# A change to a kernel

A Trainium2 kernel in Tile. Each change is traced through the code before it is run; then its result is given, and at the end why.

## The inputs

From the reference program:

~~~python
D_MODEL = 1024
BATCH = 1
SEQ = 512
DEPTH = 2
N_META = 16
CHUNK = 64
EPS = 1e-6
HG_HEADS = 4
HG_DIM = 128
HG_WIDTH = HG_HEADS * HG_DIM
RET_HEADS = 4
RET_DK = 32
RET_DV = 64
RET_QK_WIDTH = RET_HEADS * RET_DK
RET_V_WIDTH = RET_HEADS * RET_DV
ROPE_BASE = 10000.0
LRU_WIDTH = 256
LRU_BLOCKS = 4
LRU_BLOCK = LRU_WIDTH // LRU_BLOCKS
LRU_CONV = 4
LRU_C = 8.0
D_MIX = HG_WIDTH + RET_V_WIDTH + LRU_WIDTH
IN_SIZES = (HG_WIDTH, HG_WIDTH, HG_WIDTH, HG_WIDTH,
            RET_QK_WIDTH, RET_QK_WIDTH, RET_V_WIDTH, RET_V_WIDTH,
            LRU_WIDTH, LRU_WIDTH)
IN_COLS = sum(IN_SIZES)
IN_SPLITS = tuple(int(s) for s in np.cumsum(IN_SIZES)[:-1])
D_FF = 2816
FFN_CONV = 3
N_MIXERS = 2
N_ATTN_LAYERS = (DEPTH + 1) // 2
N_GMLP_LAYERS = DEPTH // 2
DIFF_HEADS = 8
DIFF_HEAD_DIM = D_MODEL // DIFF_HEADS // 2
DIFF_V_DIM = 2 * DIFF_HEAD_DIM
DIFF_QK_WIDTH = DIFF_HEADS * 2 * DIFF_HEAD_DIM
DIFF_V_WIDTH = DIFF_HEADS * DIFF_V_DIM
Q_BLOCK = 128
GMLP_GROUPS = 8
def setup_inputs(seed=0):
    out = dict(first_inputs(seed))
    for name, value in second_inputs(seed + 1).items():
        if name != "x":
            out[name + "_2"] = value
    return out
def setup_inputs(seed=0):
    import zlib
    import numpy as np
    out = dict(_drawn_inputs(seed))
    spreads = {}
    factors = {'lru_gate_a_b': 6.231, 'lru_gate_i_b': 4.59}
    for name, (base, spread) in spreads.items():
        noise = np.random.default_rng([zlib.crc32(name.encode()), seed]).standard_normal(out[name].shape)
        drawn = base * np.exp(spread * noise) if base else spread * noise
        out[name] = __import__('jax').numpy.asarray(drawn.astype(out[name].dtype))
    for name, factor in factors.items():
        out[name] = (out[name] * factor).astype(out[name].dtype)
    return out
~~~

## The kernel

This version passes the check below. Parts that the changes do not touch are left out, as marked.

~~~python
import math
from contextlib import ExitStack
import numpy as np
import concourse.bass as bass
import concourse.tile as tile
from concourse import mybir
F32 = mybir.dt.float32
F32R = mybir.dt.float32r
AF = mybir.ActivationFunctionType
ALU = mybir.AluOpType
AX = mybir.AxisListType
PSUM = bass.MemoryType.PSUM
P = 128
D = 1024
KD = D // P
T1 = 528
T2 = 512
NMETA = 16
FF = 2816
KF = FF // P
DEPTH = 2
EPS = 1e-6
LNEPS = 1e-5
FGROUPS = ((0, 6), (6, 14), (14, 22))
LEVELS = (32, 16, 8, 4, 2, 1)
TP = 576
LAM0 = 0.8 - 0.6 * math.exp(-0.3 * 0)
TABLES = {
# ... lines 29 to 32 left out
def _w1_order():
    order = []
    for h in range(4):
        order += [("f", h, 4 + h), ("q", h, h), ("v", h, 8 + h)]
    order += [("lx", 0, 22), ("lx", 1, 23), ("rq", 0, 16), ("rk", 0, 17), ("rv", 0, 18), ("rv", 1, 19)]
    order += [("hg", h, 12 + h) for h in range(4)]
    order += [("ly", 0, 24), ("ly", 1, 25), ("rg", 0, 20), ("rg", 1, 21)]
    return order
W1_ORDER = _w1_order()
_COLS = {}
# ... lines 43 to 57 left out
NCOLS = _layout_cols()
class WStream:
    RAW = 3
    SPLIT = 4
    HALF = 4 * P
    def __init__(self, nc, pool):
        self.nc, self.pool = nc, pool
        self.items, self.halves = [], []
        self.raw, self.sp = {}, {}
        self.n_dma = self.n_split = self.i = 0
    def add(self, key, ap):
        n = ap.shape[1]
        for a in range(0, n, self.HALF):
            self.halves.append((len(self.items), a, min(n, a + self.HALF)))
        self.items.append((key, ap, len(self.halves)))
    def _dma(self, upto):
        while self.n_dma < min(upto, len(self.items)):
            ap = self.items[self.n_dma][1]
            t = self.pool.tile([P, 2 * self.HALF], F32, tag="raw", name="wraw", bufs=self.RAW)
            self.nc.sync.dma_start(t[:, 0:ap.shape[1]], ap)
            self.raw[self.n_dma] = t
            self.n_dma += 1
    def prime(self):
        self._dma(self.RAW)
    def _split(self, upto):
        while self.n_split < min(upto, len(self.halves)):
            u, a, b = self.halves[self.n_split]
            self._dma(u + self.RAW)
            t, n = self.raw[u], b - a
            hi = self.pool.tile([P, self.HALF], F32R, tag="hi", name="whi", bufs=self.SPLIT)
            lo = self.pool.tile([P, self.HALF], F32R, tag="lo", name="wlo", bufs=self.SPLIT)
            self.nc.scalar.activation(out=hi[:, 0:n], in_=t[:, a:b], func=AF.Copy)
            self.nc.vector.tensor_tensor(lo[:, 0:n], t[:, a:b], hi[:, 0:n].bitcast(F32), ALU.subtract)
            self.sp[self.n_split] = (hi, lo, n // P)
            self.n_split += 1
    def get(self, key):
        u = self.halves[self.i][0]
        k, _, end = self.items[u]
        assert k == key, (k, key)
        while self.i < end:
            i = self.i
            self.i += 1
            self._split(i + self.SPLIT - 1)
            yield self.sp.pop(i)
class Model:
    def __init__(self, tc, io, stop=None):
        assert set(self.MERGE) == set(range(KD))
        self.tc, self.nc, self.io, self.stop = tc, tc.nc, io, stop
        self.pending_norm = None
        self.budget = 0.0
        self.table, self.table_load, self.table_users = None, None, []
    def col(self, name, j=0):
        c, n = _COLS[name]
        assert j < n
        return self.cols[:, c + j:c + j + 1]
    def tt(self, out, a, b, op):
        self.nc.vector.tensor_tensor(out, a, b, op)
    def ts(self, out, a, s1, op0, s2=None, op1=None):
        if op1 is None:
            self.nc.vector.tensor_scalar(out=out, in0=a, scalar1=s1, scalar2=None, op0=op0)
        else:
            self.nc.vector.tensor_scalar(out=out, in0=a, scalar1=s1, scalar2=s2, op0=op0, op1=op1)
    def stt(self, out, a, s, b, op0, op1):
        self.nc.vector.scalar_tensor_tensor(out=out, in0=a, scalar=s, in1=b, op0=op0, op1=op1)
    def after(self, later, earlier):
        self.tc.add_manual_dep(
            later.ins, earlier.ins.name,
            mybir.DependencyInfo(mybir.DependencyClass.NoSync, mybir.DependencyReason.DATA), reason="activation tables")
    def act(self, out, a, f, **k):
        want = TABLES.get(f)
        if want is not None and want != self.table:
            load = self.nc.scalar.preload_act_table_set(want)
            for i in self.table_users:
                self.after(load, i)
            self.table, self.table_load, self.table_users = want, load, []
        i = self.nc.scalar.activation(out=out, in_=a, func=f, **k)
        if want is not None:
            self.after(i, self.table_load)
            self.table_users.append(i)
    def mm(self, out, lhsT, rhs, start=True, stop=True, **k):
        self.nc.tensor.matmul(out, lhsT, rhs, start=start, stop=stop, **k)
    def split_scaled(self, src, gcol, hi, lo):
        self.act(hi, src, AF.Copy, scale=gcol)
        self.stt(lo, src, gcol, hi.bitcast(F32), ALU.mult, ALU.subtract)
    def split(self, src, hi, lo):
        self.act(hi, src, AF.Copy)
        self.tt(lo, src, hi.bitcast(F32), ALU.subtract)
    def unit(self, key, x):
        ps = self.new_g()
        parts = self.parts(ps)
        k, last = 0, self.ws.items[self.ws.halves[self.ws.i][0]][1].shape[1] // P - 1
        for hi, lo, n in self.ws.get(key):
            for j in range(n):
                wh, wl = hi[:, j * P:(j + 1) * P], lo[:, j * P:(j + 1) * P]
                xh, xl = x(k)
                for ww, xx, a, b in ((wh, xh, k == 0, False), (wh, xl, False, False), (wl, xh, False, k == last)):
                    for o, c in parts:
                        self.mm(o, ww, xx[:, c], start=a, stop=b)
                k += 1
            if self.budget and k <= last:
                self.advance(self.budget)
        if self.pending_norm is not None:
            f, self.pending_norm = self.pending_norm, None
            f()
        return ps
    def new_g(self):
        if self.T == T1:
            return self.psum.tile([P, 2, 512], F32, tag="g", name="g", bufs=2)
        return self.psum.tile([P, 512], F32, tag="g", name="g", bufs=4)
    def new_s(self):
        return self.psum.tile([P, 512], F32, tag="s", name="s", bufs=4)
    def hv(self, k):
        return self.h[k][:, T1 - self.T:T1]
    def parts(self, ps):
        if self.T == T1:
            return [(ps[:, 0, 0:264], slice(0, 264)), (ps[:, 1, 0:264], slice(264, 528))]
        return [(ps[:, :], slice(0, 512))]
    def pv(self, ps):
        if self.T == T1:
            return ps[:, :, 0:264]
        return ps[:, :]
    def tv(self, t, n0=0):
        v = t[:, n0:n0 + self.T]
        if self.T == T1:
            return v.rearrange("p (a b) -> p a b", a=2)
        return v
    def xg(self, k):
        return self.xhi[k], self.xlo[k]
    def prep(self, k, gname):
        T = self.T
        self.split_scaled(self.hv(k), self.col(gname, k), self.xhi[k][:, 0:T], self.xlo[k][:, 0:T])
        sq = self.np.tile([P, T1], F32, tag="sq", name="sq", bufs=1)
        if k == 0:
            self.act(self.ssq[:, 0:T], self.hv(k), AF.Square)
        else:
            self.act(sq[:, 0:T], self.hv(k), AF.Square)
            self.tt(self.ssq[:, 0:T], self.ssq[:, 0:T], sq[:, 0:T], ALU.add)
    def finish_norm(self):
        T = self.T
        if T == T1:
            pss = [self.new_s(), self.new_s()]
            parts = [(pss[0][:, 0:264], slice(0, 264)), (pss[1][:, 0:264], slice(264, 528))]
        else:
            pss = [self.new_s()]
            parts = [(pss[0][:, 0:512], slice(0, 512))]
        for o, c in parts:
            self.mm(o, self.ones_d, self.ssq[:, c])
        self.rsqrt_parts(self.rstd, parts, self.eps, EPS)
    def rsqrt_parts(self, out, parts, epscol, eps):
        n = max(c.stop for _, c in parts)
        w = self.np.tile([P, T1], F32, tag="nw", name="nw", bufs=1)
        x = self.np.tile([P, T1], F32, tag="nx", name="nx", bufs=1)
        for o, c in parts:
            self.act(out[:, c], o, AF.Ln, bias=epscol)
            self.ts(x[:, c], o, eps, ALU.add, -0.5, ALU.mult)
        self.act(out[:, 0:n], out[:, 0:n], AF.Exp, scale=-0.5)
        self.tt(w[:, 0:n], out[:, 0:n], out[:, 0:n], ALU.mult)
        self.tt(w[:, 0:n], w[:, 0:n], x[:, 0:n], ALU.mult)
        self.stt(out[:, 0:n], w[:, 0:n], 1.5, out[:, 0:n], ALU.add, ALU.mult)
    def units(self):
        io = self.io
        ws = self.ws
# ... lines 220 to 225 left out
        for l in range(DEPTH):
            self.ffn_units((1, l, 1), io["w2a_up"][l], io["w2a_down"][l])
            if l == 0:
                for h in range(8):
                    for n, kind in enumerate("qkv"):
                        ws.add((1, l, kind, h), io["wa_in"][n * 8 + h])
# ... lines 232 to 243 left out
    def ffn_seq(self):
        seq = []
        for gi, (a, b) in enumerate(FGROUPS):
            for n, f in enumerate(range(a, b)):
                seq.append(("up", f))
                if gi and n == 1:
                    seq.append(("down", gi - 1))
        seq.append(("down", len(FGROUPS) - 1))
        return seq
    def ffn_units(self, key, up, down):
        ws = self.ws
        for what, n in self.ffn_seq():
            if what == "up":
                ws.add(key + ("gate", n), up[n])
                ws.add(key + ("val", n), up[KF + n])
            else:
                a, b = FGROUPS[n]
                for m in range(KD):
                    ws.add(key + ("down", n, m), down[m][:, a * P:b * P])
    def run(self):
        tc, nc, io = self.tc, self.nc, self.io
        with ExitStack() as ctx:
            cp = ctx.enter_context(tc.tile_pool(name="const", bufs=1))
            hp = ctx.enter_context(tc.tile_pool(name="h", bufs=1))
            wp = ctx.enter_context(tc.tile_pool(name="w", bufs=1))
            self.np = ctx.enter_context(tc.tile_pool(name="norm", bufs=1))
            self.h = [hp.tile([P, T1], F32, name=f"h{k}") for k in range(KD)]
            self.xhi = [hp.tile([P, T1], F32R, name=f"xhi{k}") for k in range(KD)]
            self.xlo = [hp.tile([P, T1], F32R, name=f"xlo{k}") for k in range(KD)]
            self.ssq = hp.tile([P, T1], F32, name="ssq")
            self.rstd = hp.tile([P, T1], F32, name="rstd")
            self.cols = cp.tile([P, NCOLS], F32, name="cols")
            self.eps = cp.tile([P, 1], F32, name="eps")
            self.lneps = cp.tile([P, 1], F32, name="lneps")
            self.ones_d = cp.tile([P, P], F32, name="ones_d")
            self.ones_h = cp.tile([P, P], F32, name="ones_h")
            self.ones_b = cp.tile([P, P], F32, name="ones_b")
            self.ident = cp.tile([P, P], F32, name="ident")
            self.perm = cp.tile([P, P], F32, name="perm")
            self.tri = cp.tile([P, P], F32, name="tri")
            self.neg = cp.tile([P, P], F32, name="neg")
# ... lines 285 to 299 left out
            with tc.tile_pool(name="ps1", bufs=1, space=PSUM, reuse_waits="tile") as self.psum:
# ... lines 301 to 304 left out
            with tc.tile_pool(name="ps2", bufs=1, space=PSUM, reuse_waits="tile") as self.psum:
                self.block2()
    def dump(self):
        for k in range(KD):
            self.nc.sync.dma_start(self.io["dbg"][k][:, 0:self.T], self.hv(k))
    def phase(self, n):
        if self.stop == n:
            self.dump()
            return True
        return False
# ... lines 315 to 317 left out
        self.pending_norm = self.finish_norm
# ... lines 319 to 333 left out
    def ffn1(self, l):
        tc, nc = self.tc, self.nc
        nextg = f"norm_mix_g{l + 1}" if l + 1 < DEPTH else None
        with tc.tile_pool(name="ffn1", bufs=1, reuse_waits="tile") as fp:
            u = {}
            for kind in ("gate", "val"):
                for b in range(2):
                    u[kind, b] = fp.tile([P, 2 + T1], F32, name=f"u{kind}{b}")
                    nc.gpsimd.memset(u[kind, b][:, 0:2], 0.0)
            ghi, glo = {}, {}
            def conv(kind, f, ps):
                t = u[kind, f % 2]
                j = f + (KF if kind == "val" else 0)
                self.tt(self.tv(t, 2), self.pv(ps), self.tv(self.rstd), ALU.mult)
                y = fp.tile([P, T1], F32, tag="y" + kind, name="y", bufs=2)
                cw = f"ffn_conv_w{l}"
                self.act(y, t[:, 2:2 + T1], AF.Identity, scale=self.col(cw, 2 * 44 + j), bias=self.col(f"ffn_conv_b{l}", j))
                self.stt(y, t[:, 1:1 + T1], self.col(cw, 44 + j), y, ALU.mult, ALU.add)
                self.stt(y, t[:, 0:T1], self.col(cw, j), y, ALU.mult, ALU.add)
                return y
            for what, n in self.ffn_seq():
                if what == "up":
# ... lines 356 to 359 left out
                    ghi[n] = fp.tile([P, T1], F32R, tag="ghi", name="ghi", bufs=10)
                    glo[n] = fp.tile([P, T1], F32R, tag="glo", name="glo", bufs=10)
# ... lines 362 to 374 left out
    def prep_final(self, k):
        sq = self.np.tile([P, T1], F32, tag="sq", name="sq", bufs=1)
        if k == 0:
            self.act(self.ssq, self.h[k], AF.Square)
        else:
            self.act(sq, self.h[k], AF.Square)
            self.tt(self.ssq, self.ssq, sq, ALU.add)
    def block2(self):
        ps = self.new_s()
# ... lines 384 to 388 left out
        self.pending_norm = self.finish_norm
# ... lines 390 to 401 left out
    def ffn2(self, l, which, nextg):
        tc, nc = self.tc, self.nc
        key = (1, l, which)
        with tc.tile_pool(name="ffn2", bufs=1, reuse_waits="tile") as fp:
            ghi, glo = {}, {}
            for what, n in self.ffn_seq():
                if what == "up":
                    ps = self.unit(key + ("gate", n), self.xg)
                    yg = fp.tile([P, T2], F32, tag="yg", name="yg", bufs=3)
# ... lines 411 to 413 left out
                    yv = fp.tile([P, T2], F32, tag="yv", name="yv", bufs=3)
                    self.tt(yv, ps, self.rstd[:, 0:T2], ALU.mult)
                    self.tt(yv, yg, yv, ALU.mult)
                    ghi[n] = fp.tile([P, T2], F32R, tag="ghi", name="ghi", bufs=10)
                    glo[n] = fp.tile([P, T2], F32R, tag="glo", name="glo", bufs=10)
# ... lines 419 to 432 left out
    def start(self, gen, name):
        self.streams.append([gen, next(gen, None), name])
    def step(self, s):
        s[1] = next(s[0], None)
        if s[1] is None:
            self.streams.remove(s)
    def ready(self, s):
        return len(s[1]) < 3 or s[1][2]()
    def advance(self, budget):
        for s in list(self.streams):
            first = True
            while s[1] is not None and self.ready(s):
                kind, cost = s[1][:2]
                if (kind == "T" and not first) or (budget <= 0 and cost > 0):
                    break
                budget -= cost
                first = False
                self.step(s)
    def until(self, *flag):
        while flag not in self.flags:
            for s in list(self.streams):
                if self.ready(s):
                    self.step(s)
                    break
            else:
                raise AssertionError(flag)
    def finish_streams(self):
        while self.streams:
            self.advance(1000.0)
    def lb_setup(self):
        p = self.persist
        m, e0, e1, r = (p.tile([P, 4], F32, name=f"lbt{i}") for i in range(4))
        self.lbA, self.lbc1, self.lbc2 = (p.tile([P, 4], F32, name=f"lbc{i}") for i in range(3))
# ... lines 466 to 485 left out
        self.c8, self.nc8 = p.tile([P, 4], F32, name="c8"), p.tile([P, 4], F32, name="nc8")
        lam, e, s, s2, q = (p.tile([P, 4], F32, name=f"lrt{i}") for i in range(5))
# ... lines 488 to 491 left out
        self.act(e, e, AF.Exp, scale=-1.0)
# ... lines 493 to 505 left out
    MERGE = (0, 1, 2, 3, 6, 7, 4, 5)
    def mixer1(self, l):
        tc, nc, io = self.tc, self.nc, self.io
        self.streams = []
        self.flags = set()
        with ExitStack() as ctx:
            op = ctx.enter_context(tc.tile_pool(name="on", bufs=1, reuse_waits="tile"))
            self.on = [op.tile([P, T1], F32, name=f"on{k}") for k in range(KD)]
            mixp = tc.tile_pool(name="mix", bufs=1, reuse_waits="tile")
            self.mx = mx = mixp.__enter__()
            self.maskl = mx.tile([P, 7 * 64], F32, name="maskl")
            self.reset = mx.tile([P, TP], F32, name="reset")
            self.gw = mx.tile([P, 2, 2, P], F32, name="gw")
            nc.scalar.dma_start(self.reset, io["reset"])
            nc.scalar.dma_start(self.maskl, io["maskl"])
            self.sc = mx.tile([P, 4 * P], F32, name="sc")
            self.kz = mx.tile([P, 8 * P], F32, name="kz")
# ... lines 523 to 530 left out
            for kind, j, _ in W1_ORDER:
                ps = self.unit((0, l, kind, j), self.xg)
                if kind in "fqv":
# ... lines 534 to 537 left out
                    t = mx.tile([P, TP], F32, tag="h" + kind, name="h" + kind, bufs=2 if kind != "f" else 1)
# ... lines 539 to 544 left out
                elif kind == "lx":
                    t = mx.tile([P, 4 + T1], F32, tag="lx", name="lx", bufs=2)
# ... lines 547 to 551 left out
                elif kind in ("rq", "rk", "rv"):
                    t = mx.tile([P, T1], F32, tag=kind, name=kind, bufs=2 if kind == "rv" else 1)
# ... lines 554 to 557 left out
                else:
                    t = mx.tile([P, T1], F32, tag="gate", name="gate", bufs=2)
# ... lines 560 to 573 left out
            mp = ctx.enter_context(tc.tile_pool(name="merge", bufs=1, reuse_waits="tile"))
            mhi = [mp.tile([P, T1], F32R, name=f"mhi{k}") for k in range(KD)]
            mlo = [mp.tile([P, T1], F32R, name=f"mlo{k}") for k in range(KD)]
# ... lines 577 to 587 left out
    def two_parts(self):
        a, b = self.new_s(), self.new_s()
        return [(a[:, 0:264], slice(0, 264)), (b[:, 0:264], slice(264, 528))]
    def hgrn(self, l, hd, z, q, v):
        mx, nc = self.mx, self.nc
        def tmp(name, bufs):
            return mx.tile([P, TP], F32, tag=name, name=name, bufs=bufs)
# ... lines 595 to 598 left out
        self.act(t1, t1, AF.Exp, scale=-1.0)
        self.act(t1, t1, AF.Ln, bias=1.0)
# ... lines 601 to 616 left out
        eb, qe, kp, E = tmp("eb", 1), tmp("qe", 1), tmp("kp", 1), tmp("E", 2)
# ... lines 618 to 624 left out
        ps, ps2, ps3 = self.new_s(), self.new_s(), self.new_s()
# ... lines 626 to 631 left out
        vT = mx.tile([P, 640], F32, tag="vT", name="vT", bufs=1)
# ... lines 633 to 638 left out
        def level(m):
            E = tmp("E", 2)
            pt = mx.tile([P, TP], F32, tag=f"lev{m}", name="lev", bufs=1)
# ... lines 642 to 659 left out
        st = mx.tile([P, 8 * P], F32, tag="st", name="st", bufs=1)
# ... lines 661 to 668 left out
        sct = mx.tile([16, 16], F32, tag="sct", name="sct", bufs=1)
        for j in range(4):
# ... lines 671 to 677 left out
            mk = mx.tile([P, 7 * 64], F32, tag="mk", name="mk", bufs=1)
# ... lines 679 to 684 left out
        ps = self.new_s()
# ... lines 686 to 689 left out
        mk = mx.tile([P, 7 * 64], F32, tag="mk", name="mk", bufs=1)
# ... lines 691 to 705 left out
        sq, r = tmp("lev1", 1), tmp("lev2", 1)
# ... lines 707 to 712 left out
        for ps, c in parts:
# ... lines 714 to 717 left out
    def lru(self, l, x0, x1):
        mx, nc = self.mx, self.nc
        def tmp(m):
            return mx.tile([P, TP], F32, tag=f"lev{m}", name="lev", bufs=1)[:, 0:T1]
# ... lines 722 to 739 left out
        for c in range(2):
# ... lines 741 to 743 left out
            d = mx.tile([P, TP], F32, tag="E", name="E", bufs=2)[:, 0:T1]
# ... lines 745 to 758 left out
    def retention(self, l, rq, rk, v0, v1):
        mx, nc = self.mx, self.nc
        def tmp(name, bufs=1, n=T1):
            return mx.tile([P, n], F32, tag=name, name=name, bufs=bufs)
# ... lines 763 to 777 left out
        vt = []
# ... lines 779 to 788 left out
        for pair in range(2):
# ... lines 790 to 834 left out
            self.tt(o, o, r, ALU.mult)
            self.flags.add(("on", 4 + pair))
    def attention(self, l):
        tc, nc = self.tc, self.nc
        self.streams, self.flags = [], set()
        with tc.tile_pool(name="attn", bufs=1, reuse_waits="tile") as self.mx:
            mx = self.mx
            ohi = [mx.tile([P, T2], F32R, name=f"ohi{k}") for k in range(KD)]
            olo = [mx.tile([P, T2], F32R, name=f"olo{k}") for k in range(KD)]
            self.attn_setup()
            self.budget = 4.0
            raw = {}
            for h in range(8):
                for kind in "qkv":
                    ps = self.unit((1, l, kind, h), self.xg)
                    if kind == "q" and h >= 3:
                        self.until("a", h - 3)
                    t = mx.tile([P, T2], F32, tag="a" + kind, name="a" + kind, bufs=3)
                    self.tt(t, ps, self.rstd[:, 0:T2], ALU.mult)
                    raw[kind] = t
                    if kind == "v":
                        self.start(self.diff_head(raw["q"], raw["k"], raw["v"], ohi[h], olo[h], h), f"a{h}")
                    self.advance(4.0)
            self.finish_streams()
            self.budget = 0.0
            for m in range(KD):
                ps = self.unit((1, l, "aout", m), lambda k: (ohi[k], olo[k]))
                self.tt(self.hv(m), ps, self.hv(m), ALU.add)
                self.prep(m, f"ffn2_norm{l}")
            self.pending_norm = self.finish_norm
    def attn_setup(self):
        mx = self.mx
        self.lam = mx.tile([P, 1], F32, name="lam")
        self.gq = mx.tile([P, 1], F32, name="gq")
        self.gs = mx.tile([P, 1], F32, name="gs")
        pr = mx.tile([P, 2], F32, name="lampr")
        ones = mx.tile([P, P], F32, name="ones")
        self.nc.vector.memset(ones, 1.0)
        self.ts(self.gq, self.col("q_norm"), 64 ** -0.5, ALU.mult)
        self.ts(self.gs, self.col("subln"), 1.0 - LAM0, ALU.mult)
        self.tt(pr[:, 0:1], self.col("lamq1"), self.col("lamk1"), ALU.mult)
        self.tt(pr[:, 1:2], self.col("lamq2"), self.col("lamk2"), ALU.mult)
        ps = self.new_s()
        self.mm(ps[:, 0:2], ones, pr)
        self.act(pr, ps[:, 0:2], AF.Exp)
        self.tt(self.lam, pr[:, 1:2], pr[:, 0:1], ALU.subtract)
        self.ts(self.lam, self.lam, -LAM0, ALU.add)
    def diff_head(self, q, k, v, ohi, olo, h):
        mx, nc = self.mx, self.nc
        def tmp(name, bufs=2, n=T2):
            return mx.tile([P, n], F32, tag=name, name=name, bufs=bufs)
        yield "V", 0.1, lambda: h < 2 or ("qk", h - 1) in self.flags
        sq, sk = tmp("sq"), tmp("sk")
        self.act(sq, q, AF.Square)
        self.act(sk, k, AF.Square)
        yield "T", 5.2
        p1, p2, p3 = self.new_s(), self.new_s(), self.new_s()
        self.mm(p1, self.ones_b, sq)
        self.mm(p2, self.ones_b, sk)
        for j in range(4):
            nc.tensor.transpose(p3[:, j * P:(j + 1) * P], v[:, j * P:(j + 1) * P], self.ident)
        vT = tmp("vT", 3)
        self.act(vT, p3, AF.Copy)
        self.rsqrt_parts(sq, [(p1[:, :], slice(0, 512))], self.eps, EPS)
        self.stt(q, q, self.gq, sq, ALU.mult, ALU.mult)
        self.rsqrt_parts(sk, [(p2[:, :], slice(0, 512))], self.eps, EPS)
        self.stt(k, k, self.col("k_norm"), sk, ALU.mult, ALU.mult)
        self.flags.add(("qk", h))
        o = tmp("ao", 3)
        aTs = {}
        def scores(i):
            L = (i + 1) * P
            ps = (self.new_s(), self.new_s())
            for c in range(2):
                r = slice(64 * c, 64 * c + 64)
                self.mm(ps[c][:, 0:L], q[r, i * P:L], k[r, 0:L])
            return ps
        def softmax(i, ps):
            L = (i + 1) * P
            m, zz = tmp("am", 4, 2), tmp("az", 4, 2)
            p = (tmp("p0", 2), tmp("p1", 2))
            for c in range(2):
                self.tt(ps[c][:, i * P:L], ps[c][:, i * P:L], self.neg, ALU.add)
                nc.vector.tensor_reduce(out=m[:, c:c + 1], in_=ps[c][:, 0:L], op=ALU.max, axis=AX.X)
            self.ts(m, m, -1.0, ALU.mult)
            for c in range(2):
                self.act(p[c][:, 0:L], ps[c][:, 0:L], AF.Exp, bias=m[:, c:c + 1], accum_out=zz[:, c:c + 1])
            nc.vector.reciprocal(zz, zz)
            self.tt(zz[:, 1:2], zz[:, 1:2], self.lam, ALU.mult)
            self.ts(p[1][:, 0:L], p[1][:, 0:L], zz[:, 1:2], ALU.mult)
            self.stt(p[0][:, 0:L], p[0][:, 0:L], zz[:, 0:1], p[1][:, 0:L], ALU.mult, ALU.add)
            return p[0]
        def trans(i, a):
            ps = self.new_s()
            for j in range(i + 1):
                nc.tensor.transpose(ps[:, j * P:(j + 1) * P], a[:, j * P:(j + 1) * P], self.ident)
            aT = tmp("aT")
            self.act(aT[:, 0:(i + 1) * P], ps[:, 0:(i + 1) * P], AF.Copy)
            return aT
        def ov(i, aT):
            ps = self.new_s()
            for j in range(i + 1):
                self.mm(ps[:, 0:P], vT[:, j * P:(j + 1) * P], aT[:, j * P:(j + 1) * P], j == 0, j == i)
            self.act(o[:, i * P:(i + 1) * P], ps[:, 0:P], AF.Copy)
        a, aT = {}, {}
        for i in range(6):
            yield "T", 2.5 if i < 4 else 0.1
            if 2 <= i:
                ov(i - 2, aT[i - 2])
            if 1 <= i < 5:
                aT[i - 1] = trans(i - 1, a[i - 1])
            if i < 4:
                ps = scores(i)
            if i < 4:
                a[i] = softmax(i, ps)
        so = tmp("so")
        self.act(so, o, AF.Square)
        yield "T", 3.2
        p1 = self.new_s()
        self.mm(p1, self.ones_h, so)
        self.rsqrt_parts(so, [(p1[:, :], slice(0, 512))], self.eps, EPS)
        self.stt(o, o, self.gs, so, ALU.mult, ALU.mult)
        self.split(o, ohi, olo)
        self.flags.add(("a", h))
    def gmlp(self, l):
        tc, nc, io = self.tc, self.nc, self.io
        self.streams, self.flags = [], set()
        with tc.tile_pool(name="gmlp", bufs=1, reuse_waits="tile") as self.mx:
            mx = self.mx
            bv = mx.tile([P, 2 * D], F32, name="bv")
            wT = mx.tile([P, 8, P], F32, name="wT")
            wsum = mx.tile([P, 8, P], F32, name="wsum")
            bs = mx.tile([P, 8, P], F32, name="bs")
            ones = mx.tile([P, P], F32, name="gones")
# ... lines 969 to 972 left out
            vt = [mx.tile([P, 2 * D], F32, name=f"vt{n}") for n in range(4)]
            st = [mx.tile([P, 4, 6], F32, name=f"st{n}") for n in range(4)]
            self.rtok = mx.tile([P, 4], F32, name="rtok")
            self.tt(wT, wT, self.tri.rearrange("p (g t) -> p g t", g=1).to_broadcast([P, 8, P]), ALU.mult)
            for half in range(2):
                ps = self.new_s()
                self.mm(ps, ones, wT[:, 4 * half:4 * half + 4, :].rearrange("p g t -> p (g t)"))
                self.act(wsum[:, 4 * half:4 * half + 4, :].rearrange("p g t -> p (g t)"), ps, AF.Copy)
            for n in range(4):
                pss = [(self.new_g if n % 2 == 0 else self.new_s)() for _ in range(4)]
                for kp in range(4):
                    for kk, (wh, wl, _) in enumerate(self.ws.get((1, l, "gv", n, kp))):
                        k = 2 * kp + kk
                        for t in range(4):
                            c = slice(t * P, (t + 1) * P)
                            self.mm(pss[t], self.xhi[k][:, c], wh, k == 0, False)
                            self.mm(pss[t], self.xlo[k][:, c], wh, False, False)
                            self.mm(pss[t], self.xhi[k][:, c], wl, False, k == 7)
                    if n == 0 and kp == 1:
                        self.pending_norm()
                        self.pending_norm = None
                        self.token_rstd()
                c = slice(n * 512, (n + 1) * 512)
                for t in range(4):
                    self.stt(vt[t][:, c], pss[t], self.rtok[:, t:t + 1], bv[:, c], ALU.mult, ALU.add)
# ... lines 998 to 1000 left out
            def spatial():
                for t in range(4):
                    yield "V", 0.8
                    mv, r, nm = (mx.tile([P, n], F32, tag="ln" + str(i), name="ln", bufs=2) for i, n in enumerate((2, 1, 1)))
                    nc.vector.bn_aggr(out=mv, in_=st[t])
                    w, x = (mx.tile([P, 1], F32, tag="lw" + str(i), name="lw", bufs=2) for i in range(2))
                    self.act(r, mv[:, 1:2], AF.Ln, bias=self.lneps)
                    self.act(r, r, AF.Exp, scale=-0.5)
                    self.ts(x, mv[:, 1:2], LNEPS, ALU.add, -0.5, ALU.mult)
                    self.tt(w, r, r, ALU.mult)
                    self.tt(w, w, x, ALU.mult)
                    self.stt(r, w, 1.5, r, ALU.add, ALU.mult)
                    self.stt(nm, mv[:, 0:1], -1.0, r, ALU.mult, ALU.mult)
                    self.act(vt[t], vt[t], AF.Identity, scale=r, bias=nm)
                for j in range(16):
# ... lines 1016 to 1020 left out
                    tb = mx.tile([P, P], F32, tag="tb", name="tb", bufs=2)
                    s = mx.tile([P, T2], F32, tag="sg", name="sg", bufs=2)
# ... lines 1023 to 1026 left out
                    ghi[j] = mx.tile([P, T2], F32R, tag="ghi", name="ghi", bufs=9)
                    glo[j] = mx.tile([P, T2], F32R, tag="glo", name="glo", bufs=9)
                    self.split(s, ghi[j], glo[j])
            self.start(spatial(), "s")
            def out(half):
                while 8 * half + 7 not in ghi:
                    self.advance(100.0)
                for m in range(KD):
                    ps = self.unit((1, l, "gout", half, m), lambda k: (ghi[8 * half + k], glo[8 * half + k]))
                    if half == 0:
                        self.stt(self.hv(m), ps, self.col("gmlp_b_out", m), self.hv(m), ALU.add, ALU.add)
                    else:
                        self.tt(self.hv(m), ps, self.hv(m), ALU.add)
                        self.prep(m, f"ffn2_norm{l}")
            for half in range(2):
                for j in range(8 * half, 8 * half + 8):
                    ps = self.unit((1, l, "gu", j), self.xg)
                    u = mx.tile([P, T2], F32, tag="u", name="u", bufs=8)
# ... lines 1045 to 1050 left out
    def gcol(self, which, j):
        return self.col("ln_g" if which == "g" else "ln_b", j)
    def token_rstd(self):
        mx = self.mx
        ps = self.new_s()
        for t in range(4):
            self.mm(ps[:, t:t + 1], self.ssq[:, t * P:(t + 1) * P], self.ones_d[:, 0:1])
        w, x = (mx.tile([P, 4], F32, name=f"tr{i}") for i in range(2))
        r = self.rtok
        self.act(r, ps[:, 0:4], AF.Ln, bias=self.eps)
        self.act(r, r, AF.Exp, scale=-0.5)
        self.ts(x, ps[:, 0:4], EPS, ALU.add, -0.5, ALU.mult)
        self.tt(w, r, r, ALU.mult)
        self.tt(w, w, x, ALU.mult)
        self.stt(r, w, 1.5, r, ALU.add, ALU.mult)
def _tiles(w, order=None):
    K, N = w.shape
    a = w.reshape(K // P, P, N // P, P).transpose(2, 1, 0, 3).reshape(N // P, P, K)
    return a if order is None else a[order]
def _cols_of(v):
    return np.asarray(v).reshape(-1, P).T
def _twice(v):
    v = np.asarray(v).reshape(-1)
    return np.concatenate([v, v]).reshape(P, 1)
def _padded(v):
    v = np.asarray(v).reshape(-1)
    return np.concatenate([v, np.zeros(P - v.size, v.dtype)]).reshape(P, 1)
def host_arrays(i):
# ... lines 1079 to 1091 left out
    a["wa_in"] = _tiles(i["attn_w_in_2"][0])
# ... lines 1093 to 1095 left out
    a["wg_v"] = g[:, 2 * D:].reshape(4, 2, P, 4, 512).transpose(3, 0, 2, 1, 4).reshape(4, 4, P, 1024)
# ... lines 1097 to 1131 left out
    ident = np.eye(P, dtype=f)
# ... lines 1133 to 1136 left out
    ones_b = (p[:, None] // 64 == p[None, :] // 64).astype(f) / f(64)
# ... lines 1138 to 1160 left out
def body(tc, io, stop=None, **flags):
    m = Model(tc, io, stop)
    for n, v in flags.items():
        setattr(m, n, v)
    with tc.tile_pool(name="persist", bufs=1) as m.persist:
        m.run()
def kernel(**inputs):
    import concourse.bacc as _bacc
    import concourse.tile as _tile
    from concourse.bass_utils import run_bass_kernel_spmd as _run
    nc = _bacc.Bacc("TRN2", target_bir_lowering=False, num_devices=1)
    arrays = host_arrays({n: np.asarray(v) for n, v in inputs.items()})
    io = {n: nc.dram_tensor(n, a.shape, F32, kind="ExternalInput").ap() for n, a in arrays.items()}
    io["out"] = nc.dram_tensor("out", (KD, P, T2), F32, kind="ExternalOutput").ap()
    with _tile.TileContext(nc) as tc:
        body(tc, io)
    r = _run(nc, [arrays], core_ids=[0])
    return np.ascontiguousarray(r.results[0]["out"].reshape(D, T2).T)[None]
~~~

## The check

Each version is built for the chip and then run in the instruction-level simulator with its race detector on. The run must end, and the outputs must be finite and agree with the reference within bounds. A version can fail by a data race, a semaphore race, a deadlock, NaN or inf, wrong values, a read of memory that it has not written, or a refusal by the build. The simulator fills memory that was never written with NaN and refuses most reads of bytes that still belong to an earlier tile. Tile gives a tile its slot at its first write; tiles of one tag take their slots in the order in which the code first writes them, while other ready work may be reordered; a deadlock over slots is found when the kernel is built.

## Change 1, to the kernel above

~~~diff
--- before.py
+++ after.py
@@ -226,9 +226,10 @@
         for l in range(DEPTH):
             self.ffn_units((1, l, 1), io["w2a_up"][l], io["w2a_down"][l])
             if l == 0:
-                for h in range(8):
+                for g in range(2):
                     for n, kind in enumerate("qkv"):
-                        ws.add((1, l, kind, h), io["wa_in"][n * 8 + h])
+                        for kp in range(4):
+                            ws.add((1, l, kind, g, kp), io["wa_in"][2 * n + g, kp])
                 for m in range(KD):
                     ws.add((1, l, "aout", m), io["wa_out"][m])
             else:
@@ -834,6 +835,32 @@
             self.rsqrt_parts(r, parts, self.eps, EPS)
             self.tt(o, o, r, ALU.mult)
             self.flags.add(("on", 4 + pair))
+    def tok_chunk(self, keys, new):
+        pss = [new() for _ in range(4)]
+        k = 0
+        for n, key in enumerate(keys):
+            for wh, wl, _ in self.ws.get(key):
+                for t in range(4):
+                    c = slice(t * P, (t + 1) * P)
+                    self.mm(pss[t], self.xhi[k][:, c], wh, k == 0, False)
+                    self.mm(pss[t], self.xlo[k][:, c], wh, False, False)
+                    self.mm(pss[t], self.xhi[k][:, c], wl, False, k == KD - 1)
+                k += 1
+            if n == 1 and self.pending_norm is not None:
+                f, self.pending_norm = self.pending_norm, None
+                f()
+            if self.budget:
+                self.advance(self.budget)
+        return pss
+    def small_rsqrt(self, out, ms, eps, epscol, scale=1.0):
+        n = out.shape[1]
+        x, w = (self.np.tile([P, 8], F32, tag=f"sr{i}", name="sr", bufs=4)[:, 0:n] for i in range(2))
+        self.act(out, ms, AF.Ln, bias=epscol, scale=scale)
+        self.ts(x, ms, -0.5 * scale, ALU.mult, -0.5 * eps, ALU.add)
+        self.act(out, out, AF.Exp, scale=-0.5)
+        self.tt(w, out, out, ALU.mult)
+        self.tt(w, w, x, ALU.mult)
+        self.stt(out, w, 1.5, out, ALU.add, ALU.mult)
     def attention(self, l):
         tc, nc = self.tc, self.nc
         self.streams, self.flags = [], set()
@@ -841,20 +868,38 @@
             mx = self.mx
             ohi = [mx.tile([P, T2], F32R, name=f"ohi{k}") for k in range(KD)]
             olo = [mx.tile([P, T2], F32R, name=f"olo{k}") for k in range(KD)]
+            self.rtok = mx.tile([P, 4], F32, name="rtok")
             self.attn_setup()
             self.budget = 4.0
-            raw = {}
-            for h in range(8):
+            self.pending_norm = self.token_rstd
+            for g in range(2):
+                qk, rq, vt = {}, [], []
                 for kind in "qkv":
-                    ps = self.unit((1, l, kind, h), self.xg)
-                    if kind == "q" and h >= 3:
-                        self.until("a", h - 3)
-                    t = mx.tile([P, T2], F32, tag="a" + kind, name="a" + kind, bufs=3)
-                    self.tt(t, ps, self.rstd[:, 0:T2], ALU.mult)
-                    raw[kind] = t
+                    pss = self.tok_chunk([(1, l, kind, g, kp) for kp in range(4)], self.new_g)
+                    for t in range(4):
+                        r = self.rtok[:, t:t + 1]
+                        x = mx.tile([P, 512], F32, tag="a" + kind, name="a" + kind, bufs=8 if kind == "v" else 4)
+                        self.act(x, pss[t], AF.Copy, scale=r)
+                        if kind == "v":
+                            vt.append(x)
+                            continue
+                        sq = mx.tile([P, 512], F32, tag="sq", name="sq", bufs=2)
+                        ss, rr = (mx.tile([P, 8], F32, tag=f"ss{kind}{i}", name="ss", bufs=8) for i in range(2))
+                        self.act(sq, x, AF.Square)
+                        nc.vector.tensor_reduce(out=ss, in_=sq.rearrange("p (g d) -> p g d", d=64), op=ALU.add, axis=AX.X)
+                        self.small_rsqrt(rr, ss, EPS, self.eps, 1.0 / 64)
+                        if kind == "k":
+                            v = x.rearrange("p (g d) -> p g d", d=64)
+                            self.tt(v, v, rr.rearrange("p (g d) -> p g d", d=1).to_broadcast([P, 8, 64]), ALU.mult)
+                        else:
+                            rq.append(rr)
+                        qk.setdefault(kind, []).append(x)
+                    if kind == "k":
+                        for j in range(4):
+                            h = 4 * g + j
+                            self.start(self.diff_head(h, j, qk["q"], qk["k"], rq, vt, ohi[h], olo[h]), f"a{h}")
                     if kind == "v":
-                        self.start(self.diff_head(raw["q"], raw["k"], raw["v"], ohi[h], olo[h], h), f"a{h}")
-                    self.advance(4.0)
+                        self.flags.add(("v", g))
             self.finish_streams()
             self.budget = 0.0
             for m in range(KD):
@@ -879,46 +924,38 @@
         self.act(pr, ps[:, 0:2], AF.Exp)
         self.tt(self.lam, pr[:, 1:2], pr[:, 0:1], ALU.subtract)
         self.ts(self.lam, self.lam, -LAM0, ALU.add)
-    def diff_head(self, q, k, v, ohi, olo, h):
+    def diff_head(self, h, j, qs, ks, rq, vt, ohi, olo):
         mx, nc = self.mx, self.nc
+        hc = slice(j * P, (j + 1) * P)
         def tmp(name, bufs=2, n=T2):
             return mx.tile([P, n], F32, tag=name, name=name, bufs=bufs)
-        yield "V", 0.1, lambda: h < 2 or ("qk", h - 1) in self.flags
-        sq, sk = tmp("sq"), tmp("sk")
-        self.act(sq, q, AF.Square)
-        self.act(sk, k, AF.Square)
-        yield "T", 5.2
-        p1, p2, p3 = self.new_s(), self.new_s(), self.new_s()
-        self.mm(p1, self.ones_b, sq)
-        self.mm(p2, self.ones_b, sk)
-        for j in range(4):
-            nc.tensor.transpose(p3[:, j * P:(j + 1) * P], v[:, j * P:(j + 1) * P], self.ident)
-        vT = tmp("vT", 3)
-        self.act(vT, p3, AF.Copy)
-        self.rsqrt_parts(sq, [(p1[:, :], slice(0, 512))], self.eps, EPS)
-        self.stt(q, q, self.gq, sq, ALU.mult, ALU.mult)
-        self.rsqrt_parts(sk, [(p2[:, :], slice(0, 512))], self.eps, EPS)
-        self.stt(k, k, self.col("k_norm"), sk, ALU.mult, ALU.mult)
-        self.flags.add(("qk", h))
-        o = tmp("ao", 3)
-        aTs = {}
+        yield "T", 0.0, lambda: h < 4 or ("qk", h - 4) in self.flags
+        qT, kT = tmp("qT", 4), tmp("kT", 4)
+        for src, dst, g in ((qs, qT, self.gq), (ks, kT, self.col("k_norm"))):
+            ps = self.new_s()
+            for t in range(4):
+                nc.tensor.transpose(ps[:, t * P:(t + 1) * P], src[t][:, hc], self.ident)
+            self.act(dst, ps, AF.Copy, scale=g)
+        o = tmp("ao", 2)
+        so = tmp("so", 2, 4)
         def scores(i):
             L = (i + 1) * P
             ps = (self.new_s(), self.new_s())
             for c in range(2):
                 r = slice(64 * c, 64 * c + 64)
-                self.mm(ps[c][:, 0:L], q[r, i * P:L], k[r, 0:L])
+                self.mm(ps[c][:, 0:L], qT[r, i * P:L], kT[r, 0:L])
             return ps
         def softmax(i, ps):
             L = (i + 1) * P
-            m, zz = tmp("am", 4, 2), tmp("az", 4, 2)
-            p = (tmp("p0", 2), tmp("p1", 2))
+            m, zz = tmp("am", 6, 2), tmp("az", 6, 2)
+            r = rq[i][:, 2 * j:2 * j + 2]
+            p = (tmp("p0", 3), tmp("p1", 3))
             for c in range(2):
                 self.tt(ps[c][:, i * P:L], ps[c][:, i * P:L], self.neg, ALU.add)
                 nc.vector.tensor_reduce(out=m[:, c:c + 1], in_=ps[c][:, 0:L], op=ALU.max, axis=AX.X)
-            self.ts(m, m, -1.0, ALU.mult)
+            self.stt(m, m, -1.0, r, ALU.mult, ALU.mult)
             for c in range(2):
-                self.act(p[c][:, 0:L], ps[c][:, 0:L], AF.Exp, bias=m[:, c:c + 1], accum_out=zz[:, c:c + 1])
+                self.act(p[c][:, 0:L], ps[c][:, 0:L], AF.Exp, scale=r[:, c:c + 1], bias=m[:, c:c + 1], accum_out=zz[:, c:c + 1])
             nc.vector.reciprocal(zz, zz)
             self.tt(zz[:, 1:2], zz[:, 1:2], self.lam, ALU.mult)
             self.ts(p[1][:, 0:L], p[1][:, 0:L], zz[:, 1:2], ALU.mult)
@@ -926,35 +963,41 @@
             return p[0]
         def trans(i, a):
             ps = self.new_s()
-            for j in range(i + 1):
-                nc.tensor.transpose(ps[:, j * P:(j + 1) * P], a[:, j * P:(j + 1) * P], self.ident)
-            aT = tmp("aT")
+            for b in range(i + 1):
+                nc.tensor.transpose(ps[:, b * P:(b + 1) * P], a[:, b * P:(b + 1) * P], self.ident)
+            aT = tmp("aT", 3)
             self.act(aT[:, 0:(i + 1) * P], ps[:, 0:(i + 1) * P], AF.Copy)
             return aT
         def ov(i, aT):
             ps = self.new_s()
-            for j in range(i + 1):
-                self.mm(ps[:, 0:P], vT[:, j * P:(j + 1) * P], aT[:, j * P:(j + 1) * P], j == 0, j == i)
-            self.act(o[:, i * P:(i + 1) * P], ps[:, 0:P], AF.Copy)
+            for b in range(i + 1):
+                self.mm(ps[:, 0:P], aT[:, b * P:(b + 1) * P], vt[b][:, hc], b == 0, b == i)
+            oc = slice(i * P, (i + 1) * P)
+            self.act(o[:, oc], ps[:, 0:P], AF.Copy)
+            sq = tmp("osq", 2, P)
+            self.act(sq, ps[:, 0:P], AF.Square, accum_out=so[:, i:i + 1])
         a, aT = {}, {}
         for i in range(6):
-            yield "T", 2.5 if i < 4 else 0.1
+            yield "T", 2.0 if i < 4 else 0.1, lambda: i < 2 or ("v", h // 4) in self.flags
             if 2 <= i:
                 ov(i - 2, aT[i - 2])
             if 1 <= i < 5:
                 aT[i - 1] = trans(i - 1, a[i - 1])
             if i < 4:
-                ps = scores(i)
-            if i < 4:
-                a[i] = softmax(i, ps)
-        so = tmp("so")
-        self.act(so, o, AF.Square)
-        yield "T", 3.2
-        p1 = self.new_s()
-        self.mm(p1, self.ones_h, so)
-        self.rsqrt_parts(so, [(p1[:, :], slice(0, 512))], self.eps, EPS)
-        self.stt(o, o, self.gs, so, ALU.mult, ALU.mult)
-        self.split(o, ohi, olo)
+                a[i] = softmax(i, scores(i))
+            if i == 3:
+                self.flags.add(("qk", h))
+        yield "T", 1.5
+        ro = tmp("ro", 2, 4)
+        self.small_rsqrt(ro, so, EPS, self.eps, 1.0 / P)
+        ov_ = o.rearrange("p (i e) -> p i e", e=P)
+        self.tt(ov_, ov_, ro.rearrange("p (i e) -> p i e", e=1).to_broadcast([P, 4, P]), ALU.mult)
+        yield "T", 0.7
+        ps = self.new_s()
+        for i in range(4):
+            nc.tensor.transpose(ps[:, i * P:(i + 1) * P], o[:, i * P:(i + 1) * P], self.ident)
+        self.act(ohi, ps, AF.Copy, scale=self.gs)
+        self.stt(olo, ps, self.gs, ohi.bitcast(F32), ALU.mult, ALU.subtract)
         self.flags.add(("a", h))
     def gmlp(self, l):
         tc, nc, io = self.tc, self.nc, self.io
@@ -978,20 +1021,13 @@
                 ps = self.new_s()
                 self.mm(ps, ones, wT[:, 4 * half:4 * half + 4, :].rearrange("p g t -> p (g t)"))
                 self.act(wsum[:, 4 * half:4 * half + 4, :].rearrange("p g t -> p (g t)"), ps, AF.Copy)
+            norm = self.pending_norm
+            def both():
+                norm()
+                self.token_rstd()
+            self.pending_norm = both
             for n in range(4):
-                pss = [(self.new_g if n % 2 == 0 else self.new_s)() for _ in range(4)]
-                for kp in range(4):
-                    for kk, (wh, wl, _) in enumerate(self.ws.get((1, l, "gv", n, kp))):
-                        k = 2 * kp + kk
-                        for t in range(4):
-                            c = slice(t * P, (t + 1) * P)
-                            self.mm(pss[t], self.xhi[k][:, c], wh, k == 0, False)
-                            self.mm(pss[t], self.xlo[k][:, c], wh, False, False)
-                            self.mm(pss[t], self.xhi[k][:, c], wl, False, k == 7)
-                    if n == 0 and kp == 1:
-                        self.pending_norm()
-                        self.pending_norm = None
-                        self.token_rstd()
+                pss = self.tok_chunk([(1, l, "gv", n, kp) for kp in range(4)], self.new_g if n % 2 == 0 else self.new_s)
                 c = slice(n * 512, (n + 1) * 512)
                 for t in range(4):
                     self.stt(vt[t][:, c], pss[t], self.rtok[:, t:t + 1], bv[:, c], ALU.mult, ALU.add)
@@ -1003,13 +1039,7 @@
                     yield "V", 0.8
                     mv, r, nm = (mx.tile([P, n], F32, tag="ln" + str(i), name="ln", bufs=2) for i, n in enumerate((2, 1, 1)))
                     nc.vector.bn_aggr(out=mv, in_=st[t])
-                    w, x = (mx.tile([P, 1], F32, tag="lw" + str(i), name="lw", bufs=2) for i in range(2))
-                    self.act(r, mv[:, 1:2], AF.Ln, bias=self.lneps)
-                    self.act(r, r, AF.Exp, scale=-0.5)
-                    self.ts(x, mv[:, 1:2], LNEPS, ALU.add, -0.5, ALU.mult)
-                    self.tt(w, r, r, ALU.mult)
-                    self.tt(w, w, x, ALU.mult)
-                    self.stt(r, w, 1.5, r, ALU.add, ALU.mult)
+                    self.small_rsqrt(r, mv[:, 1:2], LNEPS, self.lneps)
                     self.stt(nm, mv[:, 0:1], -1.0, r, ALU.mult, ALU.mult)
                     self.act(vt[t], vt[t], AF.Identity, scale=r, bias=nm)
                 for j in range(16):
@@ -1055,18 +1085,14 @@
         ps = self.new_s()
         for t in range(4):
             self.mm(ps[:, t:t + 1], self.ssq[:, t * P:(t + 1) * P], self.ones_d[:, 0:1])
-        w, x = (mx.tile([P, 4], F32, name=f"tr{i}") for i in range(2))
-        r = self.rtok
-        self.act(r, ps[:, 0:4], AF.Ln, bias=self.eps)
-        self.act(r, r, AF.Exp, scale=-0.5)
-        self.ts(x, ps[:, 0:4], EPS, ALU.add, -0.5, ALU.mult)
-        self.tt(w, r, r, ALU.mult)
-        self.tt(w, w, x, ALU.mult)
-        self.stt(r, w, 1.5, r, ALU.add, ALU.mult)
+        self.small_rsqrt(self.rtok, ps[:, 0:4], EPS, self.eps)
 def _tiles(w, order=None):
     K, N = w.shape
     a = w.reshape(K // P, P, N // P, P).transpose(2, 1, 0, 3).reshape(N // P, P, K)
     return a if order is None else a[order]
+def _wide(w):
+    n = w.shape[1] // 512
+    return w.reshape(4, 2, P, n, 512).transpose(3, 0, 2, 1, 4).reshape(n, 4, P, 1024)
 def _cols_of(v):
     return np.asarray(v).reshape(-1, P).T
 def _twice(v):
@@ -1089,11 +1115,11 @@
     a["w2a_down"] = np.stack([_tiles(i["ffn1_w_down_2"][l]) for l in range(2)])
     a["w2b_up"] = np.stack([_tiles(i["ffn2_w_gate_up_2"][l]) for l in range(2)])
     a["w2b_down"] = np.stack([_tiles(i["ffn2_w_down_2"][l]) for l in range(2)])
-    a["wa_in"] = _tiles(i["attn_w_in_2"][0])
+    a["wa_in"] = _wide(i["attn_w_in_2"][0])
     a["wa_out"] = _tiles(i["attn_w_out_2"][0])
     g = np.asarray(i["gmlp_w_in_2"][0])
     a["wg_u"] = _tiles(g[:, :2 * D])
-    a["wg_v"] = g[:, 2 * D:].reshape(4, 2, P, 4, 512).transpose(3, 0, 2, 1, 4).reshape(4, 4, P, 1024)
+    a["wg_v"] = _wide(g[:, 2 * D:])
     a["wg_out"] = _tiles(i["gmlp_w_out_2"][0]).reshape(KD, P, 2, D).transpose(0, 2, 1, 3)
     c = {}
     for l in range(2):
~~~

### Trace

1. Hunks in order.
 - `units`: attention weights keyed `(1, l, kind, g, kp)`, from `wa_in[2 * n + g, kp]`.
 - `tok_chunk`, `small_rsqrt`: four [P,512] PSUM tiles per chunk, tags "sr0"/"sr1" with 4 buffers of [P,8].
 - `attention`: `rtok`, tags "aq"/"ak" (4 slots), "av" (8), "sq" (2), "ssq0".."ssk1" (8); streams start after kind k; `pending_norm` becomes `token_rstd`; the flag `("v", g)`.
 - `diff_head`: tags "qT"/"kT" (4), "ao" (2), "so" (2), "p0"/"p1" (3), "aT" (3), "osq" (2), "ro" (2), PSUM tag "s".
 - `gmlp`: `both()`, `tok_chunk`, `small_rsqrt`.
 - `token_rstd`: body replaced by `small_rsqrt`.
 - `_wide`, `host_arrays`: layout of `wa_in` and `wg_v`.

2. Weights. `_wide` on a [1024, 3072] array gives n=6, shape (6, 4, 128, 1024). Index 2*n+g is 0,1 for q, 2,3 for k, 4,5 for v. A unit of 1024 columns splits into two halves of 512, so `get` yields twice per key and `k` runs 0..7 over four keys. The stop falls at k == 7. For `wg_v` the same transpose was written inline before. The order of `ws.add` (g, kind, kp) is the order of the `tok_chunk` calls. This closes.

3. Token norm. Is `rtok` written before `self.act(x, pss[t], AF.Copy, scale=r)`? In the first chunk, at n == 1, `pending_norm` runs `token_rstd`, which fills `rtok[:, 0:4]` through `small_rsqrt`; the evictions follow the chunk. `self.rstd` is no longer read in `attention`. In `small_rsqrt`, x = -0.5*scale*ms - 0.5*eps and Ln takes scale*ms + eps; the Newton step (w+1.5)*out agrees. Closed by `self.small_rsqrt(self.rtok, ps[:, 0:4], EPS, self.eps)`.

4. Head arithmetic. q keeps its per-token factor out of the scores, and `rr` enters as the Exp scale; m is multiplied by -r, and r is positive, so the maximum stays the maximum. k is scaled in place before the transposes. `ov` now gives tokens on partitions, because `aT` is lhsT and `vt[b][:, hc]` is rhs, so `accum_out=so[:, i:i + 1]` sums over the 128 value columns. The final transpose restores channels on partitions. Does writing `so` column by column leave a part unread or unwritten? i = 0..3 covers [P,4]. Values agree.

5. Stream order. `advance(4.0)` runs after each key, four times a chunk. Heads 0..3 (s0..s3) start after group 0's k chunk. A "T" step runs at most once per stream per call; a cost above 0 needs budget above 0.
 - Call 1 (v chunk): the zero-cost step of all four; the q and k transposes are issued.
 - Call 2: s0 and s1 at i=0; budget 0.
 - Call 3: s0 and s1 at i=1.
 - Call 4: s0 and s1 wait at i=2 for `("v", 0)`; s2 and s3 run i=0.
 - Call 5 (group 1 q chunk): s0, s1 at i=2. Call 6: i=3.
 - Call 7: s0, s1 at i=4 cost 0.1 each, leaving 3.8; s2 i=1 leaves 1.8; s3 i=1 leaves -0.2.
 - Call 8: s0, s1 at i=5; s2 i=2; s3 i=2.
 - Call 9 (group 1 k chunk): s0 step 1.5, s1 step 1.5, leaving 1.0; s2 i=3 leaves -1.0; s3 stops.
 - Call 10: s0 runs its 0.7 step, with the final transposes.

6. Tag "p0", 3 slots. After call 4, s0.a1, s1.a1, s2.a0 and s3.a0 make four. Does s3.a0 block for ever? It waits for s0's trans(1), which comes in call 5. That transpose needs an "s" bank: s3's scores hold at most two of four, and s0.ov(0) and s0.trans(1) can take the other two. `ov(0)` writes o in slot one of "ao", and "aT" has its third slot free. trans(1) therefore proceeds as ready work and frees a1. This suspicion ends without a fault.

7. Tags "aq"/"ak", 4 slots. Group 1's q evictions need group 0's q tiles released; their readers, the transposes, were all issued in call 1. This closes on the cost `0.0` of the first yield.

8. Tag "ao", 2 slots: `o = tmp("ao", 2)`. A slot is taken at the first write, `self.act(o[:, oc], ps[:, 0:P], AF.Copy)` in `ov(0)`. s0 and s1 take both in call 5. s2.ov(0) in call 8 is the third tile, and s3.ov(0) the fourth. A slot returns only after the last reader of s0's o, the transposes `nc.tensor.transpose(ps[:, i * P:(i + 1) * P], o[...], self.ident)` of call 10, or s1's. Can those run while s2's Copy is held back? They need an "s" bank, so the bank order decides.

9. Tag "s", four banks, first writes in code order from call 8 (s0.ov(3) and s1.ov(3) drain normally, their o having slots):
 - s2.ov(0): its Copy into o waits, so its bank stays held. One held.
 - s2.trans(1), one bank, drains into "aT"; s2 scores(2), two banks, drain.
 - s3.ov(0): held as well. Two held.
 - s3.trans(1) drains; s3 scores(2) uses the two remaining banks and drains.
 - Call 9: s2.ov(1): its Copy goes to the same o without a slot. Three held.
 - s2.trans(2) uses the last bank and drains; "aT" has room, as the ov matmuls on PE released aT0 and s2's aT1.
 - s2 scores(3): c=0 takes the last bank; c=1 finds none.

10. Can scores(3) c=0 leave by itself? Its Exp takes `bias=m[:, c:c + 1]`, and m is scaled as a whole by `self.stt(m, m, -1.0, r, ALU.mult, ALU.mult)` after both reduces. The c=1 reduce needs the c=1 bank. So c=0 stays, and all four banks are held.

11. The cycle. scores(3) c=1 of s2 waits for an "s" bank; three banks wait for an "ao" slot; that slot waits for the final transposes of s0 or s1; their `ps = self.new_s()` comes later in the same tag than scores(3) c=1. First writes of one tag follow code order, so no reordering lets the transposes pass. The "g" banks cannot serve: `new_g` has its own tag, and nothing in the streams uses it.

12. Could s0 release o earlier? Its 1.5 step only rescales o in place and needs no bank; the release still needs the 0.7 step. In the old code `o` had 3 slots, v was ready before a head started, and a stream's first yield held a head back until the previous one's `("qk", h - 1)`, so that count does not carry over.

13. Remaining places. `gmlp`'s `both()` runs the old norm and then `token_rstd` at n == 1, with `rtok` allocated before it. The printed `spatial` hands `mv[:, 1:2]` to `small_rsqrt` with n=1; shapes agree. Transposes and matmuls write PSUM; ScalarE and VectorE read it with one PSUM input each, in keeping with the Trainium skill's page on PSUM.

14. Forecast: the slot cycle of steps 9 to 11 follows from the code order alone, on every schedule that keeps tag order, and the build meets it before any value is computed. A deadlock is expected.

Verdict before the run: it deadlocks (chance of passing: 8 in 100).

### Result

The version deadlocked.

~~~text
DeadlockException: Deadlock detected!
Tile ao_18967 (needed by I-19569, InstActivation from kernel.py::133) is waiting for a slot of tag 'ao' (without tag= or offset=, a tile's tag is its name) of pool 'attn' (bufs=2); all of that tag's slots are held by ao_18935, ao_18951.
Tile s_19756 (needed by I-19758, InstMatmult from kernel.py::138) is waiting for a slot of tag 's' (without tag= or offset=, a tile's tag is its name) of pool 'ps2' (bufs=4); all of that tag's slots are held by s_19567, s_19596, s_19743, s_19755.
Tile whi_20882 (needed by I-20884, InstActivation from kernel.py::89) is waiting for a slot of tag 'hi' of pool 'w' (bufs=4); all of that tag's slots are held by whi_20319, whi_20335, whi_20842, whi_20858.
Tile wraw_20921 (needed by I-20922, InstDMACopy from kernel.py::77) is waiting for a slot of tag 'raw' of pool 'w' (bufs=3); all of that tag's slots are held by wraw_20317, wraw_20840, wraw_20880.
If the tiles on a line above must be live at the same time, raise bufs= for their tag or give some of them another tag.
  line 1201, in kernel: with _tile.TileContext(nc) as tc:
~~~

## Trying a fix

Steps 8 to 11 found it: `ao_18967` waits behind `ao_18935` and `ao_18951`, and `s_19756` meets four held "s" banks. Four heads overlap, so "ao" needs four slots; "so", equally long-lived until its reciprocal root, needs four too. Single "sq" and "osq" scratch buffers offset space.

~~~diff
--- before.py
+++ after.py
@@ -884,5 +884,5 @@
                             vt.append(x)
                             continue
-                        sq = mx.tile([P, 512], F32, tag="sq", name="sq", bufs=2)
+                        sq = mx.tile([P, 512], F32, tag="sq", name="sq", bufs=1)
                         ss, rr = (mx.tile([P, 8], F32, tag=f"ss{kind}{i}", name="ss", bufs=8) for i in range(2))
                         self.act(sq, x, AF.Square)
@@ -937,6 +937,6 @@
                 nc.tensor.transpose(ps[:, t * P:(t + 1) * P], src[t][:, hc], self.ident)
             self.act(dst, ps, AF.Copy, scale=g)
-        o = tmp("ao", 2)
-        so = tmp("so", 2, 4)
+        o = tmp("ao", 4)
+        so = tmp("so", 4, 4)
         def scores(i):
             L = (i + 1) * P
@@ -975,5 +975,5 @@
             oc = slice(i * P, (i + 1) * P)
             self.act(o[:, oc], ps[:, 0:P], AF.Copy)
-            sq = tmp("osq", 2, P)
+            sq = tmp("osq", 1, P)
             self.act(sq, ps[:, 0:P], AF.Square, accum_out=so[:, i:i + 1])
         a, aT = {}, {}
~~~

Heads 0 to 3 issue their final transposes before head 4 reaches `ov(0)`, which waits for `("v", 1)`; four slots therefore cover each group, whereas three would still fill the banks with head 7's outputs. "ao" adds 4096 bytes per partition and the scratch cuts return 2560. The estimated total lies near the usable 208 KiB, so space is the main risk; pending "p0" and "aT" tiles should drain through the next transpose or `ov`. Chance of passing: 76 in 100.

The patched version passed the check.

The pass confirms that four slots for "ao" and "so" together end the build's deadlock and that the pools still fit; the patched version was not run on a chip. The patch cures the fault without added order between heads. It gives up SBUF space and the second "sq" and "osq" buffer. No run tested the "so" hunk or the two cuts alone. The total near 208 KiB includes sizes from left-out lines.

## Why change 1 failed

Tiles of one tag are first written in code order, so the final transposes that would release an "ao" slot cannot take an "s" bank ahead of the banks that the waiting heads ask for first. Before the change, three "ao" slots and `self.until("a", h - 3)` kept at most three heads live. The change starts four after one k chunk and drops that wait. The "hi" and "raw" waits were downstream: they went without an edit to either tag.

On a chip. The build stops while the instructions are being ordered, so no program exists and nothing reaches a chip.

The trace in hindsight. Steps 8 to 11 hold and decided the case, and the build's message agrees with them tile by tile. The schedule of step 5 recounts correctly through call 9. Step 12 is incomplete: it omits `self.until("a", h - 3)`, which tied the live heads to the three slots. It also leaves out "so", first written in the same `ov(0)` and read last by the 1.5 step. The patched version still has three "p0" slots and four "aq" and "ak" slots, so its pass bears out steps 6 and 7. The values and layouts argued in steps 2 to 4 and 13 agree with that pass, which compares outputs with the reference within bounds. The deadlock itself did not rest on left-out lines.

To carry over. When a change starts more interleaved streams at once, compare the streams that can reach a tag's first write with its slots, then check whether the work that frees a slot needs a bank of a shared PSUM tag that comes later in code order than banks held by the waiting work.
